# A change to a kernel

A Trainium2 kernel in raw Bass for eight cores. Each change is traced through the code before it is run; then its result is given, and at the end why.

## The inputs

From the reference program:

~~~python
D_MODEL = 1024
BATCH = 4
SEQ = 4096
DEPTH = 1
HEAD_DIM = 64
MIX_WIDTH = D_MODEL
A_WIDTH = MIX_WIDTH // 2
B_WIDTH = MIX_WIDTH - A_WIDTH
A_HEADS = A_WIDTH // HEAD_DIM
B_Q_HEADS = B_WIDTH // HEAD_DIM
B_KV_HEADS = 2
B_KV_WIDTH = B_KV_HEADS * HEAD_DIM
IN_WIDTH = 3 * A_WIDTH + B_WIDTH + 2 * B_KV_WIDTH
A_CONFIGS = ((128, 1), (512, 4), (2048, 16))
A_BLOCK = 64
B_HALF_WINDOW = 128
B_BLOCK = 128
N_GROUPS = 4
EXPERTS_PER_GROUP = 8
N_EXPERTS = N_GROUPS * EXPERTS_PER_GROUP
TOP_K = 2
D_EXPERT = D_MODEL // 2
PLE_DIM = 256
EPS = 1e-6
NEG = -1e30
kernel_name = "hybrid_dilated_swa_hiermoe_encoder"
def setup_inputs(seed: int = 0) -> dict:
    key = jax.random.key(seed)
    ks = jax.random.split(key, 20)
    f32 = jnp.float32
    def nrm(k, shape, scale):
        return jax.random.normal(k, shape, f32) * scale
    def gain(k, shape):
        return 1.0 + 0.05 * jax.random.normal(k, shape, f32)
    return {
        "x": nrm(ks[0], (BATCH, SEQ, D_MODEL), 1.0),
        "p": nrm(ks[1], (DEPTH, BATCH, SEQ, PLE_DIM), 1.0),
        "g_mix": gain(ks[2], (DEPTH, D_MODEL)),
        "w_in": nrm(ks[3], (DEPTH, D_MODEL, IN_WIDTH), D_MODEL ** -0.5),
        "sink": nrm(ks[4], (DEPTH, B_Q_HEADS), 0.5),
        "g_grp_a": gain(ks[5], (DEPTH, A_WIDTH)),
        "g_grp_b": gain(ks[6], (DEPTH, B_WIDTH)),
        "w_out": nrm(ks[7], (DEPTH, MIX_WIDTH, D_MODEL), MIX_WIDTH ** -0.5),
        "g_ffn": gain(ks[8], (DEPTH, D_MODEL)),
        "w_router_group": nrm(ks[9], (DEPTH, D_MODEL, N_GROUPS), D_MODEL ** -0.5),
        "b_router_group": nrm(ks[10], (DEPTH, N_GROUPS), 0.01),
        "w_router_expert": nrm(ks[11], (DEPTH, D_MODEL, N_EXPERTS), D_MODEL ** -0.5),
        "b_router_expert": nrm(ks[12], (DEPTH, N_EXPERTS), 0.01),
        "w_expert_gate": nrm(ks[13], (DEPTH, N_EXPERTS, D_MODEL, D_EXPERT), D_MODEL ** -0.5),
        "w_expert_up": nrm(ks[14], (DEPTH, N_EXPERTS, D_MODEL, D_EXPERT), D_MODEL ** -0.5),
        "w_expert_down": nrm(ks[15], (DEPTH, N_EXPERTS, D_EXPERT, D_MODEL), D_EXPERT ** -0.5),
        "g_ple": gain(ks[16], (DEPTH, D_MODEL)),
        "w_ple_gate": nrm(ks[17], (DEPTH, D_MODEL, D_MODEL), D_MODEL ** -0.5),
        "w_ple_proj": nrm(ks[18], (DEPTH, PLE_DIM, D_MODEL), PLE_DIM ** -0.5),
        "g_final": gain(ks[19], (D_MODEL,)),
    }
~~~

## The kernel

This version passes the check below. Parts that the changes do not touch are left out, as marked.

~~~python
import os
from contextlib import ExitStack
import numpy as np
import concourse.bass as bass
import concourse.mybir as mybir
from concourse.bass_utils import run_bass_kernel_spmd
F32 = mybir.dt.float32
BF16 = mybir.dt.bfloat16
I32 = mybir.dt.int32
U8 = mybir.dt.uint8
AF = mybir.ActivationFunctionType
ALU = mybir.AluOpType
AX = mybir.AxisListType
NTOK = 2048
NLOC = 3072
EPS = 1e-6
ARENA = 209920
NEXP = 32
CAP = 192
HC = CAP // 2
NRD = -(-NTOK // CAP) - 1
class Buf:
    __slots__ = ("name", "w", "r")
    def __init__(self, name):
        self.name = name
        self.w = None
        self.r = {}
class Sched:
    ENG = ("pe", "act", "dve", "pool", "sp")
    def __init__(self, nc, stack, tag=""):
# ... lines 31 to 42 left out
        for e in ("pe", "act", "dve", "pool"):
            self.sems[e] = stack.enter_context(nc.semaphore("s_" + tag + e))
# ... lines 45 to 67 left out
    def _deps(reads, writes):
        toks = []
        for b in reads:
            toks.append(b.w)
        for b in writes:
            toks.append(b.w)
            for k, v in b.r.items():
                toks.append((k, v))
        return toks
    def op(self, eng, fn, reads=(), writes=()):
        if self.hold is not None:
            self.hold.append(lambda: self.op(eng, fn, reads, writes))
            return
        waits = self._need(eng, self._deps(reads, writes))
        self.cnt[eng] += 1
        tok = (eng, self.cnt[eng])
        self.prog.append((eng, waits, fn, tok, 1))
        for b in reads:
            if b.r.get(eng, 0) < tok[1]:
                b.r[eng] = tok[1]
        for b in writes:
            b.w = tok
            b.r = {}
        return tok
    def dma(self, q, fn, reads=(), writes=(), sem=None):
        if self.hold is not None:
            self.hold.append(lambda: self.dma(q, fn, reads, writes, sem))
            return
        if sem is None:
            sem = "d_" + (writes[0].name if writes else reads[0].name)
        if sem not in self.sems:
            self.sems[sem] = self.stack.enter_context(self.nc.semaphore(self.tag + sem))
            self.cnt[sem] = 0
        waits = self._need(q, self._deps(reads, writes))
        self.cnt[sem] += 16
        tok = (sem, self.cnt[sem])
        self.prog.append((q, waits, fn, tok, 16))
        for b in reads:
            if b.r.get(sem, 0) < tok[1]:
                b.r[sem] = tok[1]
        for b in writes:
            b.w = tok
            b.r = {}
        return tok
    def here(self, eng, fn, reads=()):
        waits = self._need(eng, self._deps(reads, ()))
        self.prog.append((eng, waits, fn, None, 0))
    def barrier(self, skip=()):
        toks = [(k, v) for k, v in self.cnt.items() if v > 0 and k not in skip]
        for e in self.ENG:
            waits = self._need(e, toks)
            if waits:
                self.prog.append((e, waits, None, None, 0))
    def fence_marks(self):
        for k, v in self.cnt.items():
            if k in self.must and v > 0:
                self.must[k].add(v)
    def fence(self):
        for e in self.ENG:
            for k, v in self.cnt.items():
                if v > 0:
                    self.eng(e).wait_ge(self.sems[k], self.level(k, v))
    def eng(self, e):
        nc = self.nc
        return {"pe": nc.tensor, "act": nc.scalar, "dve": nc.vector, "pool": nc.gpsimd, "sp": nc.sync}[e]
    def level(self, k, v):
        if k not in self.must:
            return v
        while v not in self.rank[k]:
            v += 1
        return self.rank[k][v]
    def emit(self):
        for k, vals in self.must.items():
            for v in sorted(vals):
                if v not in self.rank[k] and v > self.last[k]:
                    self.done[k] += 1
                    self.rank[k][v] = self.done[k]
            self.last[k] = self.cnt[k]
        for eng, waits, fn, tok, inc in self.prog:
            eo = self.eng(eng)
            for k, v in waits:
                eo.wait_ge(self.sems[k], self.level(k, v))
            if fn is None:
                continue
            ins = fn(eo)
            if tok is None:
                continue
            k, v = tok
            if k in self.must:
                if v in self.rank[k]:
                    ins.then_inc(self.sems[k], 1)
            else:
                ins.then_inc(self.sems[k], inc)
        self.prog = []
class Arena:
    def __init__(self, nc, nbytes):
        self.t = nc.alloc_sbuf_tensor("arena", [128, nbytes], U8)
        self.n = nbytes
        self.top = 0
    def alloc(self, free, dtype):
        es = 4 if dtype in (F32, I32) else 2
        n = es
        for s in free:
            n *= s
        off = (self.top + 63) // 64 * 64
        assert off + n <= self.n, ("arena overflow", off + n, self.n)
        self.top = off + n
        v = self.t[:, off:off + n].bitcast(dtype)
        if len(free) == 2:
            v = v.rearrange("p (a b) -> p a b", a=free[0])
        elif len(free) == 3:
            v = v.rearrange("p (a b c) -> p a b c", a=free[0], b=free[1])
        return v
def build_nc():
    nc = bass.Bass("TRN2", target_bir_lowering=False)
    def din(name, shape):
        return nc.dram_tensor(name, list(shape), F32, kind="ExternalInput").ap()
# ... lines 185 to 202 left out
    y = nc.dram_tensor("y", [NTOK, 1024], F32, kind="ExternalOutput").ap()
    h2d = nc.dram_tensor("h2d", [NTOK, 1024], BF16).ap()
    y2 = nc.dram_tensor("y2", [2 * NTOK, 1024], F32).ap()
    wsd = nc.dram_tensor("wsd", [4, 128, 4, 2], F32).ap()
    ohd = nc.dram_tensor("ohd", [8, 128, 128], F32).ap()
    wbf = nc.dram_tensor("wbf", [NEXP, 128, 12288], BF16).ap()
    with ExitStack() as stack:
        S = Sched(nc, stack)
        A = Arena(nc, ARENA)
        ps = nc.alloc_psum_tensor("ps", [128, 8, 512], F32)
        b_ps = [Buf("ps%d" % i) for i in range(8)]
        def psb(i):
            return ps[:, i, :]
        def psb16(i):
            return ps[:, i, :].bitcast(BF16)
        early_off = A.top
# ... lines 219 to 223 left out
        before = A.alloc((128,), BF16)
        every = A.alloc((128,), BF16)
        junk4 = A.alloc((1024,), BF16)
        early_end = A.top
        ident_f = A.alloc((128,), F32)
        ident_b = A.alloc((128,), BF16)
        gT = A.alloc((32,), F32)
        esink = A.alloc((8,), F32)
        st4 = A.alloc((6, 16), F32)
        b_junk4 = Buf("junk4")
        b_stm = [Buf("stm%d" % t) for t in range(16)]
        b_st4 = [Buf("st4_%d" % t) for t in range(16)]
# ... lines 236 to 256 left out
        b_ident, b_gall, b_gT, b_wr, b_rbias, b_esink, b_gfin = [Buf(n) for n in
            ("ident", "gall", "gT", "wr", "rbias", "esink", "gfin")]
# ... lines 259 to 309 left out
        TAB_OFF = ARENA - 12288
        XHI_OFF = ARENA - 24576
        keep = A.top
        A.top = TAB_OFF
        TA = A.alloc((12, 256), BF16)
        TB = A.alloc((8, 384), BF16)
        A.top = keep
        b_tab = Buf("tab")
        CFG = ((128, 1), (512, 4), (2048, 16))
        def rstd_ops(ssq, tmp, out, n, bufs):
            S.op("dve", lambda e: e.tensor_scalar(out=tmp, in0=ssq, scalar1=1.0 / n, scalar2=EPS,
                                                  op0=ALU.mult, op1=ALU.add), reads=bufs, writes=bufs)
            S.op("act", lambda e: e.activation(out=tmp, in_=tmp, func=AF.Sqrt), reads=bufs, writes=bufs)
            S.op("dve", lambda e: e.reciprocal(out=out, in_=tmp), reads=bufs, writes=bufs)
        R1 = A.alloc((65536 // 2,), BF16)
        QT_A = R1[:, 0:8192].rearrange("p (a b) -> p a b", a=4)
        KT_A = R1[:, 8192:8192 + 12288].rearrange("p (a b) -> p a b", a=4)
        VT_A = R1[:, 20480:20480 + 12288].rearrange("p (a b) -> p a b", a=4)
# ... lines 328 to 330 left out
        QT_B = A.alloc((4, 2048), BF16)
        KT_B = A.alloc((2, 2176), BF16)
        VT_B = A.alloc((2176,), BF16)
# ... lines 334 to 370 left out
        def load_wblk(bi):
            S.dma("pool", lambda e, bi=bi: e.dma_start(
                out=wblk[bi % 2], in_=w_in[:, 768 * bi:768 * (bi + 1)].rearrange("(k p) c -> p k c", p=128)),
                writes=[b_wblk[bi % 2]])
        b_cast = {ei: Buf("cast%d" % ei) for ei in range(1, NEXP) if ei == 1 or ei % 4 != 1}
        def cast_expert(ei, after=()):
            for j in range(3):
                S.dma("pool", lambda e, j=j: e.dma_start(
                    out=wbf[ei, :, 4096 * j:4096 * (j + 1)], in_=wexp[ei, :, 4096 * j:4096 * (j + 1)],
                    max_dma_last_dim=8192), reads=list(after) if j == 0 else [], sem="d_cast%d" % ei)
            b_cast[ei].w = ("d_cast%d" % ei, S.cnt["d_cast%d" % ei])
# ... lines 382 to 406 left out
        def evac(out_ap, in_ap, reads, writes):
            evac_rr[0] += 1
            if evac_rr[0] % 2 == 0:
                S.op("act", lambda e: e.copy(out=out_ap, in_=in_ap), reads=reads, writes=writes)
            else:
                S.op("dve", lambda e: e.tensor_copy(out=out_ap, in_=in_ap), reads=reads, writes=writes)
        pbank = [2]
        def proj_fm(wb, lhs_fn, dst, dbuf, tok_blocks):
            for (t0, n) in tok_blocks:
                pb = pbank[0]
                pbank[0] = 2 + (pbank[0] - 2 + 1) % 6
                for k in range(8):
                    S.op("pe", lambda e, k=k, pb=pb, t0=t0, n=n: e.matmul(
                        psb(pb)[:, 0:n], lhsT=lhs_fn(k), rhs=hT[:, k, t0:t0 + n], start=(k == 0), stop=(k == 7)),
                        reads=[wb, b_hT[t0 // 512]], writes=[b_ps[pb]])
                evac(dst[:, t0:t0 + n], psb(pb)[:, 0:n], [b_ps[pb]], [dbuf])
# ... lines 423 to 446 left out
        S.barrier(skip=casts)
        S.emit()
        A.top = r3_off
# ... lines 450 to 453 left out
        NPT = 10
        PT = [A.alloc((2, 512), BF16) for _ in range(NPT)]
# ... lines 456 to 464 left out
        OT_BANKS = (4, 5)
        EP_BANKS = (6, 7)
        rot = {"st": 0, "pt": 0, "ot": 0, "ep": 0}
        def next_ep():
            rot["ep"] += 1
            return EP_BANKS[rot["ep"] % 2]
# ... lines 471 to 547 left out
        def v_batch(src_buf, grp, vi):
            bk = next_ep()
            for s_, (tidx, nk, src) in enumerate(grp):
                S.op("pe", lambda e, s_=s_, nk=nk, src=src: e.transpose(
                    out=psb16(bk)[0:nk, 128 * s_:128 * (s_ + 1)], in_=src, identity=ident_b),
                    reads=[src_buf, b_ident], writes=[b_ps[bk]])
            t0, n = grp[0][0], len(grp)
            nk = grp[0][1]
            S.op("dve", lambda e: e.tensor_copy(
                out=Vc[vi][0:nk, t0:t0 + n, :, 0:64],
                in_=psb16(bk)[0:nk, 0:128 * n].rearrange("p (t h c) -> p t h c", t=n, h=2)),
                reads=[b_ps[bk]], writes=[b_Vc[vi]])
        def dil(ap2, d):
            return ap2.rearrange("p (u d) -> p d u", d=d)
        groups = []
        for jj in range(4):
            for c, (_, d) in enumerate(CFG):
                N = NTOK // d // 128
# ... lines 566 to 578 left out
                def reg(c0, w, r, j, q0, bo, nk=128, qd=qd, kd=kd):
                    return (c0, w, lambda e_: kd[64 * e_:64 * e_ + 64, r, 128 * j:128 * j + nk],
                            lambda e_: qd[64 * e_:64 * e_ + 64, r, q0:q0 + w], bo)
                def vt(r, j, vid=vid, vi=vi):
                    return lambda e_, nk: Vc[vi][0:nk, vid(r, j), e_, :]
                def unit(regs, nk=128, tabs=tabs):
                    return {"regs": regs, "nk": nk, "tab": tabs, "Kb": b_KA, "Qb": b_QA, "pv": []}
                def pvs(mm, dst, src, c=c, vi=vi):
                    return {"mm": mm, "dst": dst, "src": src, "add": c > 0, "Vb": b_Vc[vi]}
# ... lines 588 to 633 left out
            def breg(c0, w, j, q0, bo, hp=hp, g=g):
                return (c0, w, lambda e_: KT_B[64 * e_:64 * e_ + 64, g, 128 * j:128 * j + 128],
                        lambda e_: QT_B[64 * e_:64 * e_ + 64, hp, q0:q0 + w], bo)
            def vt(j, vi=vi, g=g):
                return lambda e_, nk: Vc[vi][0:nk, j, g, :]
# ... lines 639 to 671 left out
        A.top = r1_off + 40960
        wout_b = A.alloc((8, 1024), BF16)
        gffn = A.alloc((1024,), F32)
        A.top = keep
# ... lines 676 to 709 left out
        S.barrier(skip=casts)
        S.emit()
        def pipeline(n, stages):
            ns = len(stages)
            for i in range(n + ns - 1):
                for s_, f_ in enumerate(stages):
                    t_ = i - s_
                    if 0 <= t_ < n:
                        f_(t_)
        A.top = XHI_OFF
        x1hi = A.alloc((6, 1024), F32)
        X1 = [x1lo[:, t, :] for t in range(10)] + [x1hi[:, t, :] for t in range(6)]
        A.top = after_o
# ... lines 723 to 732 left out
        A.top = r1_off + 61440
        Ot = [A.alloc((4, CAP), F32)]
        assert A.top <= r1_off + 65536
        A.top = r2_off + 24576
        Ot.append(A.alloc((4, CAP), F32))
        OHT = A.alloc((2, 128), F32)
# ... lines 739 to 745 left out
        b_x1 = [[Buf("x1_%d_%d" % (t, hf)) for hf in range(2)] for t in range(16)]
# ... lines 747 to 749 left out
        NSLOT = 4
        W_OFF = [r2_off, r1_off + 40960, r2_off + 24576, r2_off + 2 * 24576]
# ... lines 752 to 763 left out
        def load_expert(ei, js=(0, 1, 2)):
            s_ = ei % NSLOT
            al = olap.pop(s_, [])
            for j in js:
                if ei in b_cast:
                    S.dma("sp", lambda e, j=j: e.dma_start(
                        out=wslot[s_][:, 4096 * j:4096 * (j + 1)], in_=wbf[ei, :, 4096 * j:4096 * (j + 1)]),
                        reads=[b_cast[ei]], writes=[b_w[s_][j]] + (al if j == 0 else []), sem="h_w%d_%d" % (s_, j))
                    continue
                S.dma("pool", lambda e, j=j: e.dma_start(
                    out=wslot[s_][:, 4096 * j:4096 * (j + 1)], in_=wexp[ei, :, 4096 * j:4096 * (j + 1)],
                    max_dma_last_dim=8192), writes=[b_w[s_][j]] + (al if j == 0 else []))
# ... lines 776 to 810 left out
        def a3_s2(t):
            s = t % 3
            for hf in range(2):
                ob = 2 + (2 * t + hf) % 3
                S.op("dve", lambda e, hf=hf, ob=ob: e.tensor_tensor(
                    out=X1[t][:, 512 * hf:512 * (hf + 1)], in0=xs3[s][:, 512 * hf:512 * (hf + 1)],
                    in1=psb(ob), op=ALU.add),
                    reads=[b_xs3[s], b_ps[ob]], writes=[b_x1[t][hf]])
            S.op("act", lambda e: e.activation(out=junk4, in_=X1[t], func=AF.Square,
                                               accum_out=stm[:, 0, t:t + 1]),
                 reads=b_x1[t], writes=[b_junk4, b_stm[t]])
        def m1_r(t):
            S.op("dve", lambda e: e.tensor_scalar(out=stm[:, 1, t:t + 1], in0=stm[:, 0, t:t + 1], scalar1=1.0 / 1024,
                                                  scalar2=EPS, op0=ALU.mult, op1=ALU.add),
                 reads=[b_stm[t]], writes=[b_stm[t]])
            S.op("act", lambda e: e.activation(out=stm[:, 1, t:t + 1], in_=stm[:, 1, t:t + 1], func=AF.Sqrt),
                 reads=[b_stm[t]], writes=[b_stm[t]])
# ... lines 828 to 861 left out
        def pump(n):
            for _ in range(min(n, len(drip))):
                drip.pop(0)()
        o_ = [0]
        def carve(n):
            v = rt[:, o_[0]:o_[0] + n]
            o_[0] += n
            return v
        def r3(v):
            return v.rearrange("p (t e) -> p t e", t=4)
# ... lines 872 to 885 left out
        def bc3(v, n):
            return v.unsqueeze(2).to_broadcast([128, 4, n])
# ... lines 888 to 905 left out
        def list_end(T, bps, bi):
            T.op("dve", lambda e: e.tensor_copy(out=lid[0:HC], in_=lists[:, :, 0, :]), reads=[bps], writes=[bi])
            T.op("dve", lambda e: e.tensor_scalar(out=lnull[0:HC], in0=lid[0:HC], scalar1=0.5, scalar2=1048576.0,
                                                  op0=ALU.is_lt, op1=ALU.mult), reads=[bi], writes=[bi])
            T.op("dve", lambda e: e.scalar_tensor_tensor(out=lid[0:HC], in0=lid[0:HC], scalar=-1.0, in1=lnull[0:HC],
                                                         op0=ALU.add, op1=ALU.add), reads=[bi], writes=[bi])
            T.op("dve", lambda e: e.tensor_copy(out=dsti[0:HC], in_=lid[0:HC]), reads=[bi], writes=[bi])
            T.op("dve", lambda e: e.tensor_single_scalar(out=toki[0:HC], in_=dsti[0:HC], scalar=1,
                                                         op=ALU.arith_shift_right), reads=[bi], writes=[bi])
            T.op("dve", lambda e: e.tensor_copy(out=wall[0:HC], in_=lists[:, :, 1, :]), reads=[bps, bi], writes=[bi])
        def route(g):
            def D(fn, extra_r=(), extra_w=()):
                S.op("dve", fn, reads=[b_rt] + list(extra_r), writes=[b_rt] + list(extra_w))
            def first_max(vals, vmax, pr, n, oh):
                D(lambda e: e.reduce_max(out=vmax, in_=vals, axis=AX.X))
                D(lambda e: e.tensor_tensor(out=oh, in0=vals, in1=bc3(vmax, n), op=ALU.is_equal))
                D(lambda e: e.tensor_tensor(out=oh, in0=oh, in1=pr.unsqueeze(1).to_broadcast([128, 4, n]),
                                            op=ALU.mult), [b_rc])
                D(lambda e: e.reduce_max(out=mx, in_=oh, axis=AX.X))
                D(lambda e: e.tensor_tensor(out=oh, in0=oh, in1=bc3(mx, n), op=ALU.is_equal))
# ... lines 926 to 944 left out
            S.op("dve", lambda e: e.tensor_tensor(out=mb.rearrange("p t e -> p (t e)"), in0=OHT[:, 0, :],
                                                  in1=OHT[:, 1, :], op=ALU.add), reads=[b_OHT], writes=[b_mb])
            for c in range(2):
                S.dma("sp", lambda e, c=c: e.dma_start(out=ohd[2 * g + c], in_=OHT[:, c, :]), reads=[b_OHT],
# ... lines 949 to 953 left out
            for i, (lh, rh, t0) in enumerate(pp):
                out_ = pos[:, 32 * t0:128] if i == 0 else pos[:, 32 * t0:128].rearrange("p (t e) -> p t e", e=32)
                S.op("pe", lambda e, lh=lh, rh=rh, out_=out_, i=i: e.matmul(
                    out_, lhsT=lh, rhs=rh, start=(i == 0), stop=(i == len(pp) - 1)),
                    reads=[b_mb, b_mrun, b_rc], writes=[b_ps[5]])
            D(lambda e: e.tensor_reduce(out=msum, in_=mb.rearrange("p t e -> p e t"), axis=AX.X, op=ALU.add), [b_mb])
            D(lambda e: e.tensor_tensor(out=mrun, in0=mrun, in1=msum, op=ALU.add), [b_mrun], [b_mrun])
            D(lambda e: e.reduce_sum(out=gsum, in_=gsh, axis=AX.X))
            D(lambda e: e.tensor_scalar(out=den_, in0=ex, scalar1=1.0, scalar2=None, op0=ALU.add))
            D(lambda e: e.tensor_tensor(out=den_, in0=den_, in1=gsum, op=ALU.mult))
            D(lambda e: e.reciprocal(out=w01[:, :, 0], in_=den_))
            D(lambda e: e.tensor_tensor(out=w01[:, :, 1], in0=w01[:, :, 0], in1=ex, op=ALU.mult))
            pos4 = pos.rearrange("p (t e) -> p t e", t=4)
            tm3 = tmp.rearrange("p t g e -> p t (g e)")
            for c in range(2):
                D(lambda e, c=c: e.tensor_tensor(out=tm3, in0=pos4, in1=OHT[:, c, :].rearrange("p (t e) -> p t e", t=4),
                                                 op=ALU.mult), [b_ps[5], b_OHT])
                D(lambda e, c=c: e.reduce_sum(out=posx[:, 4 * g:4 * g + 4, c], in_=tm3, axis=AX.X), (), [b_pos])
            S.dma("sp", lambda e: e.dma_start(out=wsd[g], in_=w01), reads=[b_rt], writes=[b_ohd], sem="d_ohd")
            for c in range(2):
                list_part(S, g, c, OHT[:, c, :], (b_O, b_OHT, b_R, b_ps[1], b_pos), w01[:, :, c])
            if g == 3:
                list_end(S, b_ps[1], b_idx)
                load_expert(1)
                tot = psb(5)[:, 320:352]
                S.op("pe", lambda e: e.matmul(tot, lhsT=every, rhs=mrun, start=True, stop=True),
                     reads=[b_mrun, b_rc], writes=[b_ps[5]])
                D(lambda e: e.reduce_max(out=nmax, in_=tot, axis=AX.X), [b_ps[5]])
                D(lambda e: e.tensor_tensor(out=rct, in0=nmax.to_broadcast([128, NRD]), in1=thr, op=ALU.is_gt), [b_rc])
                D(lambda e: e.reduce_sum(out=nrf, in_=rct, axis=AX.X))
                D(lambda e: e.tensor_scalar(out=nround, in0=nrf, scalar1=1.0, scalar2=None, op0=ALU.add), (),
                  [b_nround])
        def pipeline_back(n, stages):
            ns = len(stages)
            for i in range(n + ns - 1):
                for s_ in range(ns - 1, -1, -1):
                    if 0 <= i - s_ < n:
                        stages[s_](i - s_)
                    if s_ < 3:
                        pump(8)
            pump(len(drip))
        pipeline_back(16, [a3_s0, a3_s1, a3_s2, m1_r, m1_s0, m1_s1])
        A.top = moe_off
        NX, NY = 3, 4
# ... lines 998 to 1000 left out
        hid = [A.alloc((4, CAP), BF16)]
        assert A.top <= XHI_OFF, A.top
        A.top = early_off
        sg = [A.alloc((2, CAP), F32) for _ in range(2)]
        hid.append(A.alloc((4, CAP), BF16))
        assert A.top <= early_end
        b_xtok = [[Buf("xtok%d_%d" % (i, j)) for j in range(2)] for i in range(NX)]
        b_hT = [Buf("hT0"), Buf("hT1")]
# ... lines 1009 to 1011 left out
        b_y2 = [Buf("y2_%d" % i) for i in range(NY)]
        moe_al = b_mixT + b_mixn + b_h2 + b_h2f + [b_rt, b_mb, b_mbx, b_R, b_junk4]
        class Stage:
            def __init__(self, T, bufs):
                self.T = T
                self.n = 0
                self.ps, self.w, self.xt, self.ht, self.hd, self.sgb, self.yo, self.yd = bufs
            def load_x(self, i, tok, xin, al=()):
                s = i % NX
                for j in range(2):
                    self.T.dma("pool", lambda e, j=j: e.indirect_dma_start(
                        out=xtok[s][0:HC, j, :], out_offset=None, in_=h2d,
                        in_offset=bass.IndirectOffsetOnAxis(ap=tok(j), axis=0),
                        bounds_check=bnd_tok, oob_is_err=False),
                        reads=xin, writes=[self.xt[s][j]] + (list(al) if j == 0 else []))
            def turn_x(self, i):
                s = i % 2
                for k in range(8):
                    for j in range(2):
                        c0 = (k % 4) * CAP + HC * j
                        self.T.op("pe", lambda e, k=k, j=j, c0=c0: e.transpose(
                            out=psb16(k // 4)[:, c0:c0 + HC], in_=xtok[i % NX][0:HC, j, 128 * k:128 * (k + 1)],
                            identity=ident_b[0:HC, 0:HC]), reads=[self.xt[i % NX][j]], writes=[self.ps[k // 4]])
                for hh in range(2):
                    src = psb16(hh)[:, 0:4 * CAP].rearrange("p (k t) -> p k t", k=4)
                    dst = hT_e[s][:, 4 * hh:4 * hh + 4, :]
                    if hh:
                        self.T.op("act", lambda e, src=src, dst=dst: e.copy(out=dst, in_=src),
                                  reads=[self.ps[hh]], writes=[self.ht[s]])
                    else:
                        self.T.op("dve", lambda e, src=src, dst=dst: e.tensor_copy(out=dst, in_=src),
                                  reads=[self.ps[hh]], writes=[self.ht[s]])
            def up(self, i, sl):
                s = i % 2
                for fp in range(2):
                    gb, ub = 2 + 2 * fp, 3 + 2 * fp
                    for (bk, wt, j) in ((gb, wg_b, 0), (ub, wu_b, 1)):
                        for f in (2 * fp, 2 * fp + 1):
                            c0 = CAP * (f % 2)
                            for k in range(8):
                                self.T.op("pe", lambda e, k=k, f=f, bk=bk, wt=wt, c0=c0: e.matmul(
                                    psb(bk)[:, c0:c0 + CAP], lhsT=wt[sl][:, k, 128 * f:128 * (f + 1)],
                                    rhs=hT_e[s][:, k, :], start=(k == 0), stop=(k == 7)),
                                    reads=[self.w[sl][j], self.ht[s]], writes=[self.ps[bk]])
                    self.T.op("act", lambda e, gb=gb, fp=fp: e.activation(
                        out=sg[fp].rearrange("p a b -> p (a b)"), in_=psb(gb)[:, 0:2 * CAP], func=AF.Silu),
                        reads=[self.ps[gb]], writes=[self.sgb[fp]])
                    self.T.op("dve", lambda e, ub=ub, fp=fp: e.tensor_tensor(
                        out=hid[s][:, 2 * fp:2 * fp + 2, :], in0=sg[fp],
                        in1=psb(ub)[:, 0:2 * CAP].rearrange("p (a b) -> p a b", a=2), op=ALU.mult),
                        reads=[self.sgb[fp], self.ps[ub]], writes=[self.hd[s]])
            def down(self, i, sl, wt, dst, xin):
                s = i % 2
                for j in range(2):
                    yi = (2 * i + j) % NY
                    for hf in range(2):
                        bk = 6 + hf
                        for f in range(4):
                            self.T.op("pe", lambda e, f=f, j=j, hf=hf, bk=bk: e.matmul(
                                psb(bk)[0:HC, :], lhsT=hid[s][:, f, HC * j:HC * (j + 1)],
                                rhs=wd_b[sl][:, f, 512 * hf:512 * (hf + 1)], start=(f == 0), stop=(f == 3)),
                                reads=[self.hd[s], self.w[sl][2]], writes=[self.ps[bk]])
                        if hf:
                            self.T.op("act", lambda e, j=j, hf=hf, bk=bk, yi=yi: e.activation(
                                out=yo[yi][0:HC, 512 * hf:512 * (hf + 1)], in_=psb(bk)[0:HC, :], func=AF.Copy,
                                scale=wt(j)), reads=[self.ps[bk]] + xin, writes=[self.yo[yi]])
                        else:
                            self.T.op("dve", lambda e, j=j, hf=hf, bk=bk, yi=yi: e.tensor_scalar(
                                out=yo[yi][0:HC, 512 * hf:512 * (hf + 1)], in0=psb(bk)[0:HC, :],
                                scalar1=wt(j), scalar2=None, op0=ALU.mult),
                                reads=[self.ps[bk]] + xin, writes=[self.yo[yi]])
                    self.T.dma("pool", lambda e, j=j, yi=yi: e.indirect_dma_start(
                        out=y2, out_offset=bass.IndirectOffsetOnAxis(ap=dst(j), axis=0),
                        in_=yo[yi][0:HC, :], in_offset=None, bounds_check=bnd_dst, oob_is_err=False),
                        reads=[self.yo[yi]] + xin, writes=[self.yd[yi]])
        def col(v, ei):
            return lambda j: v[0:HC, j, ei:ei + 1]
        M = Stage(S, (b_ps, b_w, b_xtok, b_hT, b_hid, b_sg, b_yo, b_y2))
        for i in range(NX):
            S.op("dve" if i < 2 else "pool", lambda e, i=i: e.memset(xtok[i], 0.0),
                 writes=b_xtok[i] + (moe_al if i in (0, 2) else []))
        for i in range(NX - 1):
            M.load_x(i, col(toki, i), [b_idx] + b_h2d)
        load_expert(2)
        load_expert(3)
        M.turn_x(0)
        A.top = W_OFF[0]
        wpg_b = A.alloc((8, 1024), BF16)
        gfin = A.alloc((1024,), F32)
        gple = A.alloc((1024,), F32)
        assert A.top <= W_OFF[0] + 24576
        A.top = W_OFF[1]
        wpp_b = A.alloc((2, 1024), BF16)
        pbf = A.alloc((16, 256), BF16)
        pT = [A.alloc((2, 128), BF16) for _ in range(2)]
        xn4 = [A.alloc((1024,), BF16) for _ in range(2)]
        hT3 = [A.alloc((8, 128), BF16) for _ in range(2)]
        assert A.top <= W_OFF[1] + 24576
        A.top = W_OFF[2]
        yt = [A.alloc((1024,), F32) for _ in range(3)]
        sgm = [A.alloc((512,), F32) for _ in range(2)]
        assert A.top <= XHI_OFF
        b_wpg, b_wpp, b_gple, b_pbf = Buf("wpg"), Buf("wpp"), Buf("gple"), Buf("pbf")
        b_pT = [Buf("pT0"), Buf("pT1")]
        b_yg = [Buf("yg%d" % t) for t in range(16)]
        b_xn4 = [Buf("xn4_0"), Buf("xn4_1")]
        b_hT3 = [Buf("hT3_0"), Buf("hT3_1")]
        b_sgm = [Buf("sgm0"), Buf("sgm1")]
        b_yt = [Buf("yt%d" % i) for i in range(3)]
        b_st4f = [Buf("st4f%d" % t) for t in range(16)]
        part = []
        for ei in range(NEXP):
            M.up(ei, ei % NSLOT)
            if ei + 1 < NEXP:
                M.turn_x(ei + 1)
            if ei + NX - 1 < NEXP:
                M.load_x(ei + NX - 1, col(toki, ei + NX - 1), [b_idx])
            M.down(ei, ei % NSLOT, col(wall, ei), col(dsti, ei), [b_idx])
            nx = ei + NSLOT
            if nx < NEXP and nx in b_cast:
                load_expert(nx)
            elif nx < NEXP:
                part = [(nx, (j,)) for j in range(3)]
            if part:
                load_expert(*part.pop(0))
            if ei == NEXP - 3:
                S.dma("pool", lambda e: e.dma_start(out=wpg_b, in_=w_pg.rearrange("(k p) c -> p k c", p=128)),
                      writes=[b_wpg] + b_w[0])
                S.dma("sp", lambda e: e.dma_start(out=gfin, in_=g_final.partition_broadcast(128)),
                      writes=[b_gfin] + b_w[0])
                S.dma("sp", lambda e: e.dma_start(out=gple, in_=g_ple.partition_broadcast(128)), writes=[b_gple])
            if ei == NEXP - 2:
                S.dma("pool", lambda e: e.dma_start(out=pbf, in_=pl.rearrange("(t p) c -> p t c", p=128)),
                      writes=[b_pbf] + b_w[1])
                S.dma("pool", lambda e: e.dma_start(out=wpp_b, in_=w_pp.rearrange("(k p) c -> p k c", p=128)),
                      writes=[b_wpp])
        for en in S.ENG:
            S.here(en, None, reads=[b_nround, b_ohd])
        S.fence_marks()
        S.emit()
        rounds = nc.values_load(nround[0:1, 0:1], min_val=1, max_val=NRD + 1,
                                skip_runtime_bounds_check_because="counts of 2048 pairs give at most NRD + 1 rounds")
        A.top = W_OFF[2]
        Ot[:] = [A.alloc((4, CAP), F32) for _ in range(2)]
        OH2 = A.alloc((2, 128), F32)
        Rt = A.alloc((4, 2, 64), F32)
        w2 = A.alloc((4, 2), F32)
        cix = A.alloc((2,), I32)
        cid = A.alloc((2,), I32)
        cw = A.alloc((2,), F32)
        assert A.top <= W_OFF[3]
        with nc.If(rounds > 1):
            S.fence()
            L_T = Sched(nc, stack, "l_")
            def clear(T):
                T.barrier()
                T.emit()
                nums = sorted(h.num for h in T.sems.values())
                assert nums[-1] - nums[0] == len(nums) - 1
                nc.all_engine_barrier(sems_to_clear=range(nums[0], nums[-1] + 1))
            nc.all_engine_barrier()
            with nc.Fori(1, rounds) as _:
                q_O = [Buf("qO0"), Buf("qO1")]
                q_H, q_R, q_P, q_p, q_i, q_w = [Buf("q%d" % i) for i in range(6)]
                L_T.op("dve", lambda e: e.tensor_scalar(out=posx, in0=posx, scalar1=-float(CAP), scalar2=None,
                                                        op0=ALU.add), writes=[q_p])
                for g in range(4):
                    L_T.dma("sp", lambda e, g=g: e.dma_start(out=OH2, in_=ohd[2 * g:2 * g + 2].rearrange("c p e -> p c e")),
# ... lines 1180 to 1186 left out
                O_T = Sched(nc, stack, "o_")
                with nc.Fori(0, NEXP) as ex_:
# ... lines 1189 to 1193 left out
                    O = Stage(O_T, [ob_ps, ob_w * 4, ob_x] + ob)
                    for j in range(3):
                        O_T.dma("pool", lambda e, j=j: e.dma_start(
                            out=wslot[3][:, 4096 * j:4096 * (j + 1)],
                            in_=wexp[bass.ds(ex_, 1), :, 4096 * j:4096 * (j + 1)].rearrange("o p f -> (o p) f"),
                            max_dma_last_dim=8192), writes=[ob_w[0][j]])
                    for dst, src in ((cix, toki), (cid, dsti), (cw, wall)):
                        O_T.dma("sp", lambda e, dst=dst, src=src: e.dma_start(
                            out=dst[0:HC, :].unsqueeze(2), in_=src[0:HC, :, bass.ds(ex_, 1)], allow_slow_non_contiguous=True), writes=[ob_c])
                    one = lambda v: lambda j: v[0:HC, j:j + 1]
                    O.load_x(0, one(cix), [ob_c])
                    O.turn_x(0)
                    O.up(0, 3)
                    O.down(0, 3, one(cw), one(cid), [ob_c])
                    clear(O_T)
            nc.all_engine_barrier()
        nc.end_ifs()
        def p_g(t, c):
            S.dma("pool", lambda e: e.indirect_dma_start(
                out=X1[t], out_offset=None, in_=y2, in_offset=bass.IndirectOffsetOnAxis(ap=yrow[:, t, c:c + 1], axis=0),
                bounds_check=bnd_dst, oob_is_err=False, compute_op=ALU.add),
                reads=b_y2, writes=[b_yg[t]] + b_x1[t])
        for i in range(16 + 3):
            if i < 16:
                p_g(i, 0)
            if i >= 3:
                p_g(i - 3, 1)
        def p_c(t):
            S.op("act", lambda e: e.activation(out=junk4, in_=X1[t], func=AF.Square,
                                               accum_out=st4[:, 0, t:t + 1]),
                 reads=b_x1[t], writes=[b_junk4, b_st4[t]])
            if t % 4 == 3:
                sl_ = slice(t - 3, t + 1)
                rstd_ops(st4[:, 0, sl_], st4[:, 1, sl_], st4[:, 2, sl_], 1024, b_st4[sl_])
        def p_n(t):
            s = t % 2
            S.op("dve", lambda e: e.scalar_tensor_tensor(
                out=xn4[s], in0=X1[t], scalar=st4[:, 2, t:t + 1], in1=gple, op0=ALU.mult, op1=ALU.mult),
                reads=b_x1[t] + [b_st4[t], b_gple], writes=[b_xn4[s]])
        def p_t(t):
            s = t % 2
            for k in range(8):
                S.op("pe", lambda e, k=k: e.transpose(
                    out=psb16(0)[:, 128 * k:128 * (k + 1)], in_=xn4[s][:, 128 * k:128 * (k + 1)],
                    identity=ident_b), reads=[b_xn4[s], b_ident], writes=[b_ps[0]])
            for c in range(2):
                S.op("pe", lambda e, c=c: e.transpose(
                    out=psb16(1)[:, 128 * c:128 * (c + 1)], in_=pbf[:, t, 128 * c:128 * (c + 1)],
                    identity=ident_b), reads=[b_pbf, b_ident], writes=[b_ps[1]])
        def p_e(t):
            s = t % 2
            S.op("act", lambda e: e.copy(out=hT3[s], in_=psb16(0).rearrange("p (k t) -> p k t", k=8)),
                 reads=[b_ps[0]], writes=[b_hT3[s]])
            S.op("act", lambda e: e.copy(
                out=pT[s], in_=psb16(1)[:, 0:256].rearrange("p (c t) -> p c t", c=2)),
                reads=[b_ps[1]], writes=[b_pT[s]])
        def p_m(t):
            s = t % 2
            for hf in range(2):
                gbk = 2 + 2 * s + hf
                for k in range(8):
                    S.op("pe", lambda e, k=k, hf=hf, gbk=gbk: e.matmul(
                        psb(gbk), lhsT=hT3[s][:, k, :], rhs=wpg_b[:, k, 512 * hf:512 * (hf + 1)],
                        start=(k == 0), stop=(k == 7)),
                        reads=[b_hT3[s], b_wpg], writes=[b_ps[gbk]])
        def p_q(t):
            s = t % 2
            for hf in range(2):
                pbk = 6 + hf
                for c in range(2):
                    S.op("pe", lambda e, c=c, hf=hf, pbk=pbk: e.matmul(
                        psb(pbk), lhsT=pT[s][:, c, :], rhs=wpp_b[:, c, 512 * hf:512 * (hf + 1)],
                        start=(c == 0), stop=(c == 1)),
                        reads=[b_pT[s], b_wpp], writes=[b_ps[pbk]])
        def p_a(t):
            s = t % 2
            for hf in range(2):
                gbk = 2 + 2 * s + hf
                S.op("act", lambda e, hf=hf, gbk=gbk: e.activation(out=sgm[hf], in_=psb(gbk), func=AF.Sigmoid),
                     reads=[b_ps[gbk]], writes=[b_sgm[hf]])
        def p_d(t):
            for hf in range(2):
                S.op("dve", lambda e, hf=hf: e.tensor_tensor(out=sgm[hf], in0=sgm[hf], in1=psb(6 + hf), op=ALU.mult),
                     reads=[b_sgm[hf], b_ps[6 + hf]], writes=[b_sgm[hf]])
            for hf in range(2):
                S.op("dve", lambda e, hf=hf: e.tensor_tensor(
                    out=X1[t][:, 512 * hf:512 * (hf + 1)], in0=X1[t][:, 512 * hf:512 * (hf + 1)],
                    in1=sgm[hf], op=ALU.add), reads=[b_sgm[hf], b_x1[t][hf]], writes=[b_x1[t][hf]])
        def p_f(t):
            S.op("act", lambda e: e.activation(out=junk4, in_=X1[t], func=AF.Square,
                                               accum_out=st4[:, 3, t:t + 1]),
                 reads=b_x1[t], writes=[b_junk4, b_st4f[t]])
        def p_r(t):
            if t % 4 == 3:
                sl_ = slice(t - 3, t + 1)
                rstd_ops(st4[:, 3, sl_], st4[:, 4, sl_], st4[:, 5, sl_], 1024, b_st4f[sl_])
        def p_y(t):
            s = t % 3
            S.op("dve", lambda e: e.scalar_tensor_tensor(
                out=yt[s], in0=X1[t], scalar=st4[:, 5, t:t + 1], in1=gfin, op0=ALU.mult, op1=ALU.mult),
                reads=b_x1[t] + [b_st4f[t], b_gfin], writes=[b_yt[s]])
            S.dma("sp", lambda e: e.dma_start(out=y[128 * t:128 * (t + 1), :], in_=yt[s]),
                  reads=[b_yt[s]], sem="d_y%d" % s)
        order = ((p_e, 6), (p_a, 7), (p_m, 6), (p_t, 5), (p_d, 7), (p_q, 6), (p_n, 4), (p_c, 0), (p_f, 8), (p_y, 12), (p_r, 8))
        for i in range(16 + 12):
            for f_, lag_ in order:
                if 0 <= i - lag_ < 16:
                    f_(i - lag_)
        S.barrier()
        S.emit()
    return nc
_NC_CACHE = {}
def _get_nc():
    if "nc" not in _NC_CACHE:
        _NC_CACHE["nc"] = build_nc()
    return _NC_CACHE["nc"]
def kernel(x, p, g_mix, w_in, sink, g_grp_a, g_grp_b, w_out, g_ffn,
           w_router_group, b_router_group, w_router_expert, b_router_expert,
           w_expert_gate, w_expert_up, w_expert_down, g_ple, w_ple_gate, w_ple_proj,
           g_final):
    f = lambda a: np.ascontiguousarray(np.asarray(a, dtype=np.float32))
    x = f(x)
    p = f(p)
    wexp = np.empty((NEXP, 128, 12288), np.float32)
    wexp[:, :, 0:4096] = f(w_expert_gate[0]).reshape(NEXP, 8, 128, 512).transpose(0, 2, 1, 3).reshape(NEXP, 128, 4096)
    wexp[:, :, 4096:8192] = f(w_expert_up[0]).reshape(NEXP, 8, 128, 512).transpose(0, 2, 1, 3).reshape(NEXP, 128, 4096)
    wexp[:, :, 8192:] = f(w_expert_down[0]).reshape(NEXP, 4, 128, 1024).transpose(0, 2, 1, 3).reshape(NEXP, 128, 4096)
    shared = {
# ... lines 1322 to 1331 left out
        b, hf = c // 2, c % 2
# ... lines 1333 to 1346 left out
        b, hf = c // 2, c % 2
# ... lines 1348 to 1354 left out
~~~

## The check

Each version is built for the chip and then run in the instruction-level simulator with its race detector on. The run must end, and the outputs must be finite and agree with the reference within bounds. A version can fail by a data race, a semaphore race, a deadlock, NaN or inf, wrong values, a read of memory that it has not written, or a refusal by the build. The simulator fills memory that was never written with NaN and refuses most reads of bytes that still belong to an earlier tile. The race detector takes semaphore waits and drains, with what follows from them, as order. Queue order serves between TensorE's matmuls and transposes, except in the row-tile case below; on another engine it does not order a compute instruction's write after an earlier compute instruction's read, whatever the distance. It also counts as data races, when nothing orders them, two engines on one PSUM bank and 32-partition quadrant, reads included; two matmuls from different row tiles of one tiling mode into one bank and quadrant; and two Pool instructions in which different Q7 cores both read or both write the same 16 partitions, the cores being counted from each operand's start partition. A wait on an engine's compute instruction covers its earlier compute instructions. Most reads of SBUF or PSUM bytes last written under another tensor's name are refused, padding included.

## Change 1, to the kernel above

~~~diff
--- before.py
+++ after.py
@@ -1103,20 +1103,26 @@
         A.top = W_OFF[1]
         wpp_b = A.alloc((2, 1024), BF16)
         pbf = A.alloc((16, 256), BF16)
-        pT = [A.alloc((2, 128), BF16) for _ in range(2)]
+        pT = A.alloc((32, 128), BF16)
+        yt = [A.alloc((1024,), F32)]
+        assert A.top <= W_OFF[1] + 24576
+        A.top = W_OFF[2]
+        yt += [A.alloc((1024,), F32) for _ in range(2)]
+        FL = 4
+        ss, ry, ru = [A.alloc((16 + FL, 2), F32) for _ in range(3)]
+        b_ss = [Buf("ss%d" % i) for i in range(16 + FL)]
+        junk5 = A.alloc((1024,), BF16)
         xn4 = [A.alloc((1024,), BF16) for _ in range(2)]
         hT3 = [A.alloc((8, 128), BF16) for _ in range(2)]
-        assert A.top <= W_OFF[1] + 24576
-        A.top = W_OFF[2]
-        yt = [A.alloc((1024,), F32) for _ in range(3)]
         sgm = [A.alloc((512,), F32) for _ in range(2)]
         assert A.top <= XHI_OFF
         b_wpg, b_wpp, b_gple, b_pbf = Buf("wpg"), Buf("wpp"), Buf("gple"), Buf("pbf")
-        b_pT = [Buf("pT0"), Buf("pT1")]
+        b_pT = Buf("pT")
         b_yg = [Buf("yg%d" % t) for t in range(16)]
         b_xn4 = [Buf("xn4_0"), Buf("xn4_1")]
         b_hT3 = [Buf("hT3_0"), Buf("hT3_1")]
         b_sgm = [Buf("sgm0"), Buf("sgm1")]
+        b_junk5 = Buf("junk5")
         b_yt = [Buf("yt%d" % i) for i in range(3)]
         b_st4f = [Buf("st4f%d" % t) for t in range(16)]
         part = []
@@ -1213,40 +1219,52 @@
                 out=X1[t], out_offset=None, in_=y2, in_offset=bass.IndirectOffsetOnAxis(ap=yrow[:, t, c:c + 1], axis=0),
                 bounds_check=bnd_dst, oob_is_err=False, compute_op=ALU.add),
                 reads=b_y2, writes=[b_yg[t]] + b_x1[t])
-        for i in range(16 + 3):
-            if i < 16:
-                p_g(i, 0)
-            if i >= 3:
-                p_g(i - 3, 1)
+        for t in range(19):
+            if t < 16:
+                p_g(t, 0)
+            if t >= 3:
+                p_g(t - 3, 1)
+        for q in range(4):
+            for i in range(8):
+                S.op("pe", lambda e, i=i: e.transpose(
+                    out=psb16(q % 2)[:, 128 * i:128 * (i + 1)], in_=pbf[:, 4 * q + i // 2, 128 * (i % 2):128 * (i % 2 + 1)],
+                    identity=ident_b), reads=[b_pbf, b_ident], writes=[b_ps[q % 2]])
+            S.op("act", lambda e: e.copy(out=pT[:, 8 * q:8 * q + 8, :],
+                                         in_=psb16(q % 2).rearrange("p (c t) -> p c t", c=8)),
+                 reads=[b_ps[q % 2]], writes=[b_pT])
+        S.op("pool", lambda e: e.memset(ss, 1.0), writes=b_ss)
         def p_c(t):
-            S.op("act", lambda e: e.activation(out=junk4, in_=X1[t], func=AF.Square,
-                                               accum_out=st4[:, 0, t:t + 1]),
-                 reads=b_x1[t], writes=[b_junk4, b_st4[t]])
-            if t % 4 == 3:
-                sl_ = slice(t - 3, t + 1)
-                rstd_ops(st4[:, 0, sl_], st4[:, 1, sl_], st4[:, 2, sl_], 1024, b_st4[sl_])
+            S.op("act", lambda e: e.activation(out=junk5, in_=X1[t], func=AF.Square, scale=1.0 / 32,
+                                               accum_out=ss[:, t, 0:1]),
+                 reads=b_x1[t], writes=[b_junk5, b_ss[t]])
+        def p_s(i):
+            b = [b_ss[i]]
+            x, y0, u = ss[:, i, :], ry[:, i, :], ru[:, i, :]
+            S.op("dve", lambda e: e.tensor_scalar(out=x, in0=x, scalar1=EPS, scalar2=None, op0=ALU.add), reads=b, writes=b)
+            S.op("dve", lambda e: e.tensor_single_scalar(out=u.bitcast(I32), in_=x.bitcast(I32), scalar=1,
+                                                         op=ALU.arith_shift_right), reads=b, writes=b)
+            S.op("dve", lambda e: e.tensor_scalar(out=y0.bitcast(I32), in0=u.bitcast(I32), scalar1=-1.0,
+                                                  scalar2=1597463007.0, op0=ALU.mult, op1=ALU.add), reads=b, writes=b)
+            for _ in range(3):
+                S.op("pool", lambda e: e.tensor_tensor(out=u, in0=y0, in1=y0, op=ALU.mult), reads=b, writes=b)
+                S.op("pool", lambda e: e.tensor_tensor(out=u, in0=u, in1=x, op=ALU.mult), reads=b, writes=b)
+                S.op("pool", lambda e: e.tensor_scalar(out=u, in0=u, scalar1=-0.5, scalar2=1.5, op0=ALU.mult,
+                                                       op1=ALU.add), reads=b, writes=b)
+                S.op("pool", lambda e: e.tensor_tensor(out=y0, in0=y0, in1=u, op=ALU.mult), reads=b, writes=b)
         def p_n(t):
             s = t % 2
-            S.op("dve", lambda e: e.scalar_tensor_tensor(
-                out=xn4[s], in0=X1[t], scalar=st4[:, 2, t:t + 1], in1=gple, op0=ALU.mult, op1=ALU.mult),
-                reads=b_x1[t] + [b_st4[t], b_gple], writes=[b_xn4[s]])
+            S.op("dve", lambda e: e.tensor_tensor(out=xn4[s], in0=X1[t], in1=gple, op=ALU.mult),
+                 reads=b_x1[t] + [b_gple], writes=[b_xn4[s]])
         def p_t(t):
             s = t % 2
             for k in range(8):
                 S.op("pe", lambda e, k=k: e.transpose(
-                    out=psb16(0)[:, 128 * k:128 * (k + 1)], in_=xn4[s][:, 128 * k:128 * (k + 1)],
-                    identity=ident_b), reads=[b_xn4[s], b_ident], writes=[b_ps[0]])
-            for c in range(2):
-                S.op("pe", lambda e, c=c: e.transpose(
-                    out=psb16(1)[:, 128 * c:128 * (c + 1)], in_=pbf[:, t, 128 * c:128 * (c + 1)],
-                    identity=ident_b), reads=[b_pbf, b_ident], writes=[b_ps[1]])
+                    out=psb16(s)[:, 128 * k:128 * (k + 1)], in_=xn4[s][:, 128 * k:128 * (k + 1)],
+                    identity=ident_b), reads=[b_xn4[s], b_ident], writes=[b_ps[s]])
         def p_e(t):
             s = t % 2
-            S.op("act", lambda e: e.copy(out=hT3[s], in_=psb16(0).rearrange("p (k t) -> p k t", k=8)),
-                 reads=[b_ps[0]], writes=[b_hT3[s]])
-            S.op("act", lambda e: e.copy(
-                out=pT[s], in_=psb16(1)[:, 0:256].rearrange("p (c t) -> p c t", c=2)),
-                reads=[b_ps[1]], writes=[b_pT[s]])
+            S.op("act", lambda e: e.copy(out=hT3[s], in_=psb16(s).rearrange("p (k t) -> p k t", k=8)),
+                 reads=[b_ps[s]], writes=[b_hT3[s]])
         def p_m(t):
             s = t % 2
             for hf in range(2):
@@ -1262,15 +1280,16 @@
                 pbk = 6 + hf
                 for c in range(2):
                     S.op("pe", lambda e, c=c, hf=hf, pbk=pbk: e.matmul(
-                        psb(pbk), lhsT=pT[s][:, c, :], rhs=wpp_b[:, c, 512 * hf:512 * (hf + 1)],
+                        psb(pbk), lhsT=pT[:, 2 * t + c, :], rhs=wpp_b[:, c, 512 * hf:512 * (hf + 1)],
                         start=(c == 0), stop=(c == 1)),
-                        reads=[b_pT[s], b_wpp], writes=[b_ps[pbk]])
+                        reads=[b_pT, b_wpp], writes=[b_ps[pbk]])
         def p_a(t):
             s = t % 2
             for hf in range(2):
                 gbk = 2 + 2 * s + hf
-                S.op("act", lambda e, hf=hf, gbk=gbk: e.activation(out=sgm[hf], in_=psb(gbk), func=AF.Sigmoid),
-                     reads=[b_ps[gbk]], writes=[b_sgm[hf]])
+                S.op("act", lambda e, hf=hf, gbk=gbk: e.activation(out=sgm[hf], in_=psb(gbk), func=AF.Sigmoid,
+                                                                   scale=ry[:, t, 0:1]),
+                     reads=[b_ps[gbk], b_ss[t]], writes=[b_sgm[hf]])
         def p_d(t):
             for hf in range(2):
                 S.op("dve", lambda e, hf=hf: e.tensor_tensor(out=sgm[hf], in0=sgm[hf], in1=psb(6 + hf), op=ALU.mult),
@@ -1280,24 +1299,21 @@
                     out=X1[t][:, 512 * hf:512 * (hf + 1)], in0=X1[t][:, 512 * hf:512 * (hf + 1)],
                     in1=sgm[hf], op=ALU.add), reads=[b_sgm[hf], b_x1[t][hf]], writes=[b_x1[t][hf]])
         def p_f(t):
-            S.op("act", lambda e: e.activation(out=junk4, in_=X1[t], func=AF.Square,
-                                               accum_out=st4[:, 3, t:t + 1]),
-                 reads=b_x1[t], writes=[b_junk4, b_st4f[t]])
-        def p_r(t):
-            if t % 4 == 3:
-                sl_ = slice(t - 3, t + 1)
-                rstd_ops(st4[:, 3, sl_], st4[:, 4, sl_], st4[:, 5, sl_], 1024, b_st4f[sl_])
+            S.op("act", lambda e: e.activation(out=junk5, in_=X1[t], func=AF.Square, scale=1.0 / 32,
+                                               accum_out=ss[:, t + FL, 1:2]),
+                 reads=b_x1[t], writes=[b_junk5, b_ss[t + FL]])
         def p_y(t):
             s = t % 3
             S.op("dve", lambda e: e.scalar_tensor_tensor(
-                out=yt[s], in0=X1[t], scalar=st4[:, 5, t:t + 1], in1=gfin, op0=ALU.mult, op1=ALU.mult),
-                reads=b_x1[t] + [b_st4f[t], b_gfin], writes=[b_yt[s]])
+                out=yt[s], in0=X1[t], scalar=ry[:, t + FL, 1:2], in1=gfin, op0=ALU.mult, op1=ALU.mult),
+                reads=b_x1[t] + [b_ss[t + FL], b_gfin], writes=[b_yt[s]])
             S.dma("sp", lambda e: e.dma_start(out=y[128 * t:128 * (t + 1), :], in_=yt[s]),
                   reads=[b_yt[s]], sem="d_y%d" % s)
-        order = ((p_e, 6), (p_a, 7), (p_m, 6), (p_t, 5), (p_d, 7), (p_q, 6), (p_n, 4), (p_c, 0), (p_f, 8), (p_y, 12), (p_r, 8))
-        for i in range(16 + 12):
-            for f_, lag_ in order:
-                if 0 <= i - lag_ < 16:
+        order = ((p_e, 2, 16), (p_a, 3, 16), (p_m, 2, 16), (p_t, 1, 16), (p_d, 3, 16), (p_q, 2, 16), (p_n, 0, 16), (p_c, 0, 16),
+                 (p_f, 4, 16), (p_s, 0, 16 + FL), (p_y, 5, 16))
+        for i in range(16 + 5):
+            for f_, lag_, n_ in order:
+                if 0 <= i - lag_ < n_:
                     f_(i - lag_)
         S.barrier()
         S.emit()
~~~

### Trace

1. The diff, hunk by hunk.
- Allocation: `pT` becomes one (32,128) BF16 tile at `W_OFF[1]` and `yt[0]` follows it. `yt[1..2]`, `ss`, `ry`, `ru`, `junk5`, `xn4`, `hT3` and `sgm` are at `W_OFF[2]`. New Bufs are `b_ss` (20), `b_junk5` and a single `b_pT`.
- Gather loop: renamed index only, `p_g` calls as before.
- New `for q in range(4)` loop: 8 PE transposes of `pbf` into `psb16(q % 2)`, then an ACT copy into `pT[:, 8q:8q+8]`. Banks 0 and 1.
- New Pool memset of `ss`.
- `p_c` and `p_f`: Square with scale 1/32, sums into `ss` columns 0 and 1.
- `p_s`: bit-trick inverse square root on DVE and Pool.
- `p_n`: no norm factor. `p_t` and `p_e`: bank `s` instead of 0, no `pbf` part.
- `p_q`: reads `pT[:, 2*t + c]`. `p_a`: sigmoid scale from `ry`. `p_y`: scalar from `ry[:, t+FL, 1]`. `order` gets new lags and counts.

2. Space at `W_OFF[1]`: 4096 (`wpp_b`) + 8192 (`pbf`) + 32*128*2 = 8192 (`pT`) + 4096 (`yt[0]`) = 24576. The assert is `<= W_OFF[1] + 24576`, exactly met, with every piece a multiple of 64 (the printed offsets are round; `r1_off` comes from `alloc`, which aligns to 64).

3. Space at `W_OFF[2]`: `yt` 8192; `ss` 8192..8352, `ry` 8384..8544, `ru` 8576..8736; `junk5` 8768..10816; `xn4` to 14912; `hT3` to 19008; `sgm` to 23104. This is inside the 24576-byte slot, where the earlier code reached 16384. Slot 3 starts beyond it, so the assert holds.

4. Do the new writers at `W_OFF[2]` overtake PE reads of expert 30's weights (30 % 4 = 2)? The Pool memset of `ss` names only `b_ss`. It stands after the `p_g` calls in the Pool queue, and `p_g` has `reads=b_y2`. Those waits cover the scatters of experts 30 and 31, each issued after Pool waited for `b_yo`, whose ACT and DVE writers waited for `b_ps[6]` and `b_ps[7]` from PE. So PE has passed `up(30)` and `down(30)`. For `junk5` and `xn4`, the writers read `b_x1[t]`, last written by `p_g(t,1)`, behind the same chain. Ordered.

5. `pT` and slot 1: expert 29 was read by PE before the new transposes in the PE queue, and the ACT copy waits for PE through `b_ps[q % 2]`. `pbf` was loaded with `writes=[b_pbf] + b_w[1]`, and the transposes read `b_pbf`. The overflow rounds use `W_OFF[2]` and `wslot[3]` and end in `nc.all_engine_barrier()`. No conflict there.

6. When do the lambdas of the `q` loop run? `S.op` does `self.prog.append((eng, waits, fn, tok, 1))`. The function is called only in `emit`: `ins = fn(eo)`. The transpose is `lambda e, i=i: e.transpose(out=psb16(q % 2)[...], in_=pbf[:, 4 * q + i // 2, ...])`. It binds `i` but not `q`. The copy is `lambda e: e.copy(out=pT[:, 8 * q:8 * q + 8, :], in_=psb16(q % 2)...)`, which also leaves `q` free. Other loops in this code bind their index (`k=k`, `c=c`, `hf=hf`) or take `t` as a function parameter. Here `q` is a local of `build_nc`, and nothing printed after the loop assigns it. The next `S.emit()` is the last one, so `q` is 3 in all 36 functions.

7. What is emitted against what is tracked. The `reads` and `writes` lists are evaluated at the call, so they follow the true `q`:
- q=0: tracked bank 0, emitted transposes of `pbf[:, 12..15]` into bank 1, copy from bank 1 to `pT[:, 24:32]`.
- q=1: tracked bank 1, emitted bank 1.
- q=2: tracked bank 0, emitted bank 1.
- q=3: tracked bank 1, emitted bank 1.

8. Do the waits still order bank 1? ACT copy q=0 waits for the q=0 transposes, by the token of `b_ps[0]`. The transposes of q=1 have deps `b_pbf`, `b_ident` and the state of `b_ps[1]`, which holds PE's and ACT's uses from `turn_x(31)`. The q=0 copy is recorded in `b_ps[0].r`, so PE does not wait for it. PE runs straight from the q=0 transposes to the q=1 transposes, writing bank 1, while ACT reads bank 1 for the q=0 copy. Nothing else makes PE wait for that copy: the q=1 group is the next PE work. It holds for q=2 against copy q=1 too, because q=2 waits only on copy q=0. The Trainium skill's PSUM page says TensorE write with ScalarE read on one bank and quadrant at once is a collision, and that hardware does not arbitrate. This is both an overlap of bytes and a bank conflict.

9. Values, if it went on: `pT[:, 0:24]` is never written by the loop and keeps expert 29's old bytes (written arena bytes, so no unwritten read). `p_q(t)` for t = 0..11 would multiply those. The y rows would be wrong, but only at the end comparison, after the race.

10. `p_s`, first trip i=0: `p_c(0)` comes before it in `order`, column 1 is 1.0 from the memset, and the deps go through `b_ss[0]`. Middle trip i=4: `p_f(0)` writes `ss[:, 4, 1]` before `p_s(4)`, and `p_y(0)` at i=5 reads `ry[:, 4, 1]`. Last i=19: column 0 is 1.0, `p_f(15)` fills column 1, and `p_y(15)` at i=20 follows. The shift acts on int32 as in `toki`. The magic `u*-1 + 1597463007` is rounded to fp32's 24 bits, which three Newton steps absorb. Operands are all SBUF on Pool, 128 partitions from 0, so each core meets its own partitions only. Whether `_need` emits same-engine waits is in left-out lines.

11. `p_e(t)`, `p_a`, `p_m`, `p_t` at lags 2, 3, 2, 1: `p_e(t)` at i=t+2 reads bank `t % 2` before `p_t(t+1)` writes the other one. `p_t(t+2)` at i=t+3 waits by `b_ps[s]`. `p_a(t)` is issued at t+3 after `p_m(t)` at t+2, banks 2+2s. Its pointer scale `ry[:, t, 0:1]` is covered by `b_ss[t]`. `p_n` without the factor is compensated because the gate product is linear. Nothing closes badly here.

12. Weighing. The late-bound `q` sends all four groups to bank 1 while the dependencies alternate between 0 and 1. The PE write against the ACT read is unordered on every schedule and is met right after the gathers are issued. The wrong `pT` would show only at the end. The forecast is a data race on PSUM bank 1.

Verdict before the run: it fails with a data race (chance of passing: 3 in 100).

### Result

The version failed with a data race.

~~~text
PsumBankConflict: PSUM bank conflict (core 0): Activation READ(ps) and the earlier PE WRITE(ps) both use PSUM bank 1, partitions 0-31, and nothing orders them: the earlier instruction is PE instruction #7179 and engine Activation is only synchronized with PE instructions through #7171.
Prior Instruction I-13740 :  PE Matmult out=[dt.bfloat16@ps_set+1920:[[8192, 128], [1, 128]]] in=[dt.bfloat16@arena_set+2720:[[104960, 128], [1, 128]], dt.bfloat16@arena_set+30976:[[104960, 128], [1, 128]]] start_tensor_calc=True stop_tensor_calc=True is_transpose=True tile_size=(128, 128) tile_position=(0, 0)  update:S[s_pe]++1
Current Instruction I-13732 : ACT TensorCopy out=[dt.bfloat16@arena_set+34176:[[104960, 128], [1, 1024]]] in=[dt.bfloat16@ps_set+1024:[[8192, 128], [1, 1024]]]  update:S[s_act]++1
~~~

## Trying a fix

Steps 6 to 8 found it. ACT I-13732, the q=0 copy, reads `ps+1024` and is ordered through PE #7171; PE #7179 is the q=1 group's i=7 transpose into `ps+1920`. Output `arena+34176` is `pT[:, 24:32]`. Both lambdas must bind `q` when recorded.

~~~diff
--- before.py
+++ after.py
@@ -1227,8 +1227,8 @@
         for q in range(4):
             for i in range(8):
-                S.op("pe", lambda e, i=i: e.transpose(
+                S.op("pe", lambda e, q=q, i=i: e.transpose(
                     out=psb16(q % 2)[:, 128 * i:128 * (i + 1)], in_=pbf[:, 4 * q + i // 2, 128 * (i % 2):128 * (i % 2 + 1)],
                     identity=ident_b), reads=[b_pbf, b_ident], writes=[b_ps[q % 2]])
-            S.op("act", lambda e: e.copy(out=pT[:, 8 * q:8 * q + 8, :],
+            S.op("act", lambda e, q=q: e.copy(out=pT[:, 8 * q:8 * q + 8, :],
                                          in_=psb16(q % 2).rearrange("p (c t) -> p c t", c=8)),
                  reads=[b_ps[q % 2]], writes=[b_pT])
~~~

Emitted banks now equal the tracked ones: group q=1 uses bank 1 beside the copy of bank 0, and q=2 waits for that copy. The four copies fill all 32 slices of `pT`. No space or semaphore is added. The remaining risk lies in code the race hid: the inverse root in `p_s`, its same-engine waits in left-out lines, and the late norm factor. The closures of `p_s` are local to each call, so passing is likely. Chance of passing: 88 in 100.

The patched version passed the check.

The pass confirms that binding `q` in both lambdas removes the conflict; the patched version was not run on a chip. The patch cures the fault: emitted banks and `pT` slices now match the listed Bufs, with no added wait. It gives up nothing of the change, and a group can still be transposed in one bank while the other is copied. The printed lines show no other place to mend.

## Why change 1 failed

The rule, from the message and the Trainium skill's PSUM page: two engines on one bank and quadrant must be ordered. Before the change, `p_t` and `p_e` named banks 0 and 1 as literals in access and Buf alike, and `t` was a function parameter. A chip would be harmed: unarbitrated collisions are possible, and `pT[:, 0:24]` is never filled, so y would be wrong (not run).

The trace in hindsight. Steps 6 to 8 decided it, and they hold. The addresses in the message show one odd `q` in both instructions; that it is 3 follows from the late binding. The space sums recount to 24576 and 23104, and 32 + 4 functions give 36. Steps 8 and 10 lean on `_need`, which is left out. The second fault, wrong y from stale `pT[:, 0:24]` in step 9, was not reached by the failing run, and the patched version lacks it. Its pass, in the simulator, also fits the closures of steps 2 to 5, 10 and 11, including the exactly full `W_OFF[1]` slot and the inverse square root.

To carry over. Where a lambda runs later than it is recorded, check each name it uses that is assigned another value before it runs, whether by a loop header or in a loop body: it must be bound as a default or be local to a function call that does not assign it again. Then compare the bank and slice at emit time with the Buf listed at the call.
